# A change to a kernel

A Trainium2 kernel in raw Bass. Each change is traced through the code before it is run; then its result is given, and at the end why.

## The inputs

From the reference program:

~~~python
D_MODEL = 1024
BATCH = 1
SEQ = 1024
DEPTH = 2
DEC_BATCH = 1
DEC_SEQ = 32
PAST_LEN = 1024
CHUNK = 64
HEAD_DIM = 64
A_HEADS = 8
A_KV = 2
A_GROUP = A_HEADS // A_KV
IDX_HEADS = 4
IDX_DIM = 64
IDX_SCALE = (IDX_DIM ** -0.5) * (IDX_HEADS ** -0.5)
TOPK_MAX = 256
Q_BLOCK = 128
B_HEADS = 4
B_KV = 1
B_GROUP = B_HEADS // B_KV
WINDOW = 128
WIN_CHUNKS = WINDOW // CHUNK
M_HEADS = 4
N_MEM = 256
ROPE_THETA = 10000.0
EPS = 1e-6
A_W = A_HEADS * HEAD_DIM
B_W = B_HEADS * HEAD_DIM
M_W = M_HEADS * HEAD_DIM
MIX_W = A_W + B_W + M_W
IN_WIDTHS = (A_W, A_KV * HEAD_DIM, A_KV * HEAD_DIM, IDX_HEADS * IDX_DIM, IDX_DIM, IDX_HEADS,
             B_W, B_KV * HEAD_DIM, B_KV * HEAD_DIM, M_W, MIX_W)
IN_W = sum(IN_WIDTHS)
kernel_name = "hybrid_stream_dsa_swa_sink_mem_step"
_drawn_inputs = setup_inputs
def setup_inputs(seed: int = 0) -> dict:
    key = jax.random.key(seed)
    ks = jax.random.split(key, 18)
    f32 = jnp.float32
    nrm = lambda k, shape, scale: (jax.random.normal(k, shape, f32) * scale).astype(f32)
    return {
        "x_prompt": nrm(ks[0], (BATCH, SEQ, D_MODEL), 1.0),
        "x_sample": nrm(ks[1], (DEC_BATCH, DEC_SEQ, D_MODEL), 1.0),
        "mem_prompt": nrm(ks[2], (BATCH, N_MEM, D_MODEL), 1.0),
        "cache_a_k": nrm(ks[3], (DEPTH, DEC_BATCH, PAST_LEN, A_KV, HEAD_DIM), 1.0),
        "cache_a_v": nrm(ks[4], (DEPTH, DEC_BATCH, PAST_LEN, A_KV, HEAD_DIM), 1.0),
        "cache_idx_k": nrm(ks[5], (DEPTH, DEC_BATCH, PAST_LEN, IDX_DIM), 1.0),
        "cache_swa_k": nrm(ks[6], (DEPTH, DEC_BATCH, WINDOW, B_KV, HEAD_DIM), 1.0),
        "cache_swa_v": nrm(ks[7], (DEPTH, DEC_BATCH, WINDOW, B_KV, HEAD_DIM), 1.0),
        "cache_mem_k": nrm(ks[8], (DEPTH, DEC_BATCH, N_MEM, M_HEADS, HEAD_DIM), 1.0),
        "cache_mem_v": nrm(ks[9], (DEPTH, DEC_BATCH, N_MEM, M_HEADS, HEAD_DIM), 1.0),
        "g_norm": 1.0 + nrm(ks[10], (DEPTH, D_MODEL), 0.01),
        "w_in": nrm(ks[11], (DEPTH, D_MODEL, IN_W), D_MODEL ** -0.5),
        "sink": nrm(ks[12], (DEPTH, B_HEADS), 0.5),
        "g_mem": 1.0 + nrm(ks[13], (DEPTH, D_MODEL), 0.01),
        "w_mem_kv": nrm(ks[14], (DEPTH, D_MODEL, 2 * M_W), D_MODEL ** -0.5),
        "w_out": nrm(ks[15], (DEPTH, MIX_W, D_MODEL), MIX_W ** -0.5),
        "g_final": 1.0 + nrm(ks[16], (D_MODEL,), 0.01),
    }
def setup_inputs(seed=0):
    import zlib
    import numpy as np
    out = dict(_drawn_inputs(seed))
    spreads = {}
    factors = {'g_norm': 5.248, 'sink': 8.0, 'g_mem': 5.55, 'g_final': 5.716}
    for name, (base, spread) in spreads.items():
        noise = np.random.default_rng([zlib.crc32(name.encode()), seed]).standard_normal(out[name].shape)
        drawn = base * np.exp(spread * noise) if base else spread * noise
        out[name] = __import__('jax').numpy.asarray(drawn.astype(out[name].dtype))
    for name, factor in factors.items():
        out[name] = (out[name] * factor).astype(out[name].dtype)
    return out
~~~

## The kernel

This version passes the check below. Parts that the changes do not touch are left out, as marked.

~~~python
from contextlib import ExitStack
import concourse.bass as bass
from concourse import mybir
ALU = mybir.AluOpType
ACT = mybir.ActivationFunctionType
F32 = mybir.dt.float32
BF16 = mybir.dt.bfloat16
U32 = mybir.dt.uint32
I32 = mybir.dt.int32
AX_X = mybir.AxisListType.X
P = 128
D_MODEL = 1024
KD = D_MODEL // P
SEQ, DEC, PAST, N_MEM, DEPTH = 1024, 32, 1024, 256, 2
CHUNK, HD = 64, 64
NT = SEQ // P
SMP = NT
TILES = NT + 1
NTOK = SEQ + DEC
ROWS = [P] * NT + [DEC]
A_HEADS, A_KV, IDX_HEADS, B_HEADS, M_HEADS = 8, 2, 4, 4, 4
TOPK = min(256, SEQ // 4)
# ... lines 23 to 26 left out
NEG = -3.0e38
C_AQ, C_AK, C_AV, C_IQ, C_IK, C_IW, C_BQ, C_BK, C_BV, C_MQ, C_GATE, C_END = (
    0, 512, 640, 768, 1024, 1088, 1092, 1348, 1412, 1476, 1732, 2756)
R_IQ, R_AK, R_IK, R_BQ, R_BK, R_END = 0, 256, 384, 512, 768, 896
NKEYS = [P * (t + 1) for t in range(NT)] + [PAST + DEC]
KEY_OFF = [sum(NKEYS[:t]) for t in range(TILES + 1)]
SEARCHED = [t for t in range(TILES) if NKEYS[t] > TOPK]
NS = len(SEARCHED)
SLOT = [0, 2, 1, 3]
# ... lines 36 to 39 left out
THIRD = NTOK // 3
# ... lines 41 to 44 left out
def keys_of(item):
    t, kind, _ = item
    return NKEYS[t] if kind == "A" else N_MEM if kind == "M" else P if t == 0 else 2 * P if t < SMP else P + DEC
def groups_of(item):
    n = keys_of(item)
    blocks = [(b, min(P, n - b * P)) for b in range(-(-n // P))]
    at_once = P // ROWS[item[0]]
    if item[1] == "M":
        pairs = [(0, 1), (2, 3)] if at_once == 1 else [range(4)]
        return [[(h, b, w) for h in heads for b, w in blocks] for heads in pairs]
    whole = [blk for blk in blocks if blk[1] == P]
# ... lines 56 to 63 stand in the diff
    return -(-min(NKEYS[ITEMS[i][0]], 1024) // 512)
def ends_scores(i, j):
# ... lines 66 to 71 left out
def scores_by_batch(first, last):
    at, early = [[] for _ in range(last[len(ITEMS) - 1] + 1)], []
    for i in range(1, len(ITEMS)):
        units, before = score_steps(i), buffer_of(i)[1]
# ... lines 76 to 82 left out
def attention_steps():
    plan = batches()
    first, last = {}, {}
    for b, groups in enumerate(plan):
        for i, _ in groups:
            first.setdefault(i, b)
            last[i] = b
    early, scores = scores_by_batch(first, last)
# ... lines 91 to 106 left out
        done = t and (kind == "M" or ((kind, kv) == ("A", 1) and q == score_steps(q[1])[-1]))
# ... lines 108 to 118 left out
    steps, waiting, mixes = [("EXTRA",)] + early, [], []
    for b, groups in enumerate(plan):
# ... lines 121 to 130 left out
        steps += waiting
        waiting = [d for q in scores[b] for d in divisors(q)]
    steps += mixes + waiting + products(plan[-1])
    return steps + [s for t, c in ((NT - 1, 1), (SMP, 0)) for s in (("OUT", t, c), ("ADD", t, c))]
def scalar_order(steps):
    order, scores, last = [], [], None
    for s in steps:
# ... lines 138 to 144 stand in the diff
        last = s[0]
    return order + scores
def buffer_of(i):
# ... lines 148 to 157 stand in the diff
        steps += index[2:3]
# ... lines 159 to 168 stand in the diff
    for f in range(KD):
        if f == KD - 1:
            steps += [("QK", 0, 0)]
        steps.append(("GATE", f))
        if f == 0:
            steps.append(("QUERIES_T", SMP))
        steps += [("COUNT",)] * min(3 if f in (0, 3) else 2, SEARCH_STEPS - steps.count(("COUNT",)))
    assert steps.count(("COUNT",)) == SEARCH_STEPS
    return steps + attention_steps()
def kv_dmas(b, before):
    return sum(5 if t >= NT - 1 else 3 for t in range(b, before, 2))
# ... lines 180 to 192 left out
            a += 1
    return score, turn, att
# ... lines 195 to 203 stand in the diff
    return ROWS[n] if n < TILES else P
def turn_use(step, q=0):
    return TURN_USE[step + (("q", q),)]
def hybrid_stream_kernel(nc, x_prompt, x_sample, mem_prompt, cache_a_k, cache_a_v, cache_idx_k,
# ... lines 208 to 211 left out
    with ExitStack() as ctx:
        def sb(name, shape, dt=F32):
            return ctx.enter_context(nc.sbuf_tensor(name, shape, dt))
        first_sem = []
        def sem(name):
            s = ctx.enter_context(nc.semaphore(name))
            first_sem.append(s)
            return s
        score_ps = [ctx.enter_context(nc.psum_tensor(f"score_ps{b}", [P, 1024], F32)) for b in range(2)]
        turn_ps = [ctx.enter_context(nc.psum_tensor(f"turn_ps{b}", [P, 4, P], F32)) for b in range(2)]
        out_a_ps = ctx.enter_context(nc.psum_tensor("out_a_ps", [P, 4, P], F32))
        out_bm_ps = ctx.enter_context(nc.psum_tensor("out_bm_ps", [P, 4, P], F32))
# ... lines 224 to 229 stand in the diff
        sink_sb = sb("sink_sb", [P, B_HEADS])
        sumsq = sb("sumsq", [P, 16])
# ... lines 232 to 239 left out
        iqT = query_mem[:, 0:2 * NTOK].rearrange("p (j n) -> p j n", j=2)
        ikT = query_mem[:, 2 * NTOK:2 * NTOK + 2080]
# ... lines 242 to 252 left out
        bias = sb("bias", [P, KEY_OFF[TILES]])
        iw = sb("iw", [P, TILES, IDX_HEADS])
        iw_abs = sb("iw_abs", [P, TILES, IDX_HEADS])
        iw_sign = sb("iw_sign", [P, TILES, IDX_HEADS])
# ... lines 257 to 263 left out
        relu_sb = [work[:, 1056 * b:1056 * (b + 1)] for b in range(2)]
# ... lines 265 to 271 left out
        index_relu = [prob_bm[b][:, :] for b in range(2)]
        signs = [work[:, 3648 + 528 * c:4176 + 528 * c].bitcast(BF16) for c in range(len(BY_ACT))]
        cache_k_sb = work[:, 3648:4672].rearrange("p (b n) -> p b n", b=NT)
        cache_i_sb = work[:, 4672:5696].rearrange("p (b n) -> p b n", b=NT)
# ... lines 276 to 279 left out
        gate_w0 = work[:, 6720:7744].rearrange("p (k n) -> p k n", k=KD)
        extra_sb = sb("extra_sb", [DEC, 2, 4 * DEC])
# ... lines 282 to 288 stand in the diff
        found, bit, trial, flips, kept = (sb(n, [P, NS], U32) for n in ("found", "bit", "trial", "flips", "kept"))
        count, quota, margin, least, need = (sb(n, [P, NS]) for n in ("count", "quota", "margin", "least", "need"))
# ... lines 291 to 293 left out
        last_loaded = [sem(f"last_loaded{t}") for t in range(TILES)]
# ... lines 295 to 312 left out
        mem_stored = sem("mem_stored")
        rope_done = sem("rope_done")
# ... lines 315 to 321 stand in the diff
        gate_stored = [sem(f"gate_stored{b}") for b in range(2)]
        neg_top_done = sem("neg_top_done")
        prob_done = sem("prob_done")
        pv_done = sem("pv_done")
        inv_made = [sem(f"inv_made_{s}") for s in ("a", "bm")]
        divided = sem("divided")
        norm_written = [sem(f"norm_written_{s}") for s in ("a", "bm")]
        norm_loaded = [sem(f"norm_loaded_{s}") for s in ("a", "bm")]
        gate_scaled = [sem(f"gate_scaled_{s}") for s in ("a", "bm")]
# ... lines 331 to 334 left out
        dve_seq = sem("dve_seq")
        pool_seq = sem("pool_seq")
        layer_sems = list(first_sem)
        class Order:
            def __init__(self, eng, s):
                self.eng, self.sem, self.n = eng, s, 0
            def link(self, ins):
                self.n += 1
                ins.then_inc(self.sem, 1)
                self.eng.wait_ge(self.sem, self.n)
        def scores_made(eng, step):
            eng.wait_ge(score_full, SCORE_USE[step] + 1)
        def scores_taken(eng, step):
            u = SCORE_USE[step]
            eng.wait_ge(score_free[u % 2], u // 2 + 1)
        def turn_made(eng, step, q=0):
            eng.wait_ge(turn_full, turn_use(step, q) + 1)
        def turn_taken(eng, step, q=0):
# ... lines 353 to 363 stand in the diff
            b, is_a = buffer_of(i)[0], ITEMS[i][1] == "A"
            return (prob_a if is_a else prob_bm)[b], top[b + 2 * is_a], neg_top[b + 2 * is_a]
        def sum_cols(i, j):
# ... lines 367 to 369 left out
            return 8 + 4 * (j // 2) + j % 2 + (0 if kind == "B" else 2)
        def gate_banks(f):
            ps = score_ps[SCORE_USE[("GATE", f)] % 2]
# ... lines 373 to 383 left out
        def rope_rows(ops, eng, x, w, heads, r, t, seq, before, done):
            half = HD // 2
            def table(c0, c1):
                return rope_sb[0:r, t:t + 1, c0:c1].broadcast_to([r, heads, c1 - c0])
            if t:
                eng.wait_ge(done, t)
            ops.tensor_tensor(w[:, :, 0:half], x[:, :, half:HD], table(HD, HD + half), ALU.mult).then_inc(seq, 1)
            ops.tensor_tensor(w[:, :, half:HD], x[:, :, 0:half], table(HD + half, 2 * HD), ALU.mult
                              ).then_inc(seq, 1)
            eng.wait_ge(seq, before + 2)
            ops.tensor_tensor(x, x, table(0, HD), ALU.mult).then_inc(seq, 1)
            eng.wait_ge(seq, before + 3)
            ops.tensor_tensor(x, x, w, ALU.add).then_inc(done, 1)
        with nc.Block() as block:
            @block.sync
            def _(sp):
                sp.dma_start(rope_sb[:, 0:NT, :], rope_table[0:SEQ, :].rearrange("(t p) c -> p t c", p=P)
                             ).then_inc(rope_loaded, 16)
                sp.dma_start(rope_sb[0:DEC, SMP, :], rope_table[SEQ:NTOK, :]).then_inc(rope_loaded, 16)
                sp.wait_ge(rope_loaded, 32)
            @block.gpsimd
# ... lines 405 to 414 stand in the diff
                pool.wait_ge(start_made, 2)
                nc.gpsimd.affine_select(out=ident[:, :], in_=ident[:, :], compare_op=ALU.not_equal, fill=1.0,
                                        base=0, pattern=[[-1, P]], channel_multiplier=1).then_inc(start_made, 1)
                pool.wait_ge(start_made, 3)
                nc.gpsimd.memset(window_mask[0:CHUNK, 2 * P - CHUNK:], NEG).then_inc(start_made, 1)
                pool.wait_ge(start_made, 4)
                nc.gpsimd.memset(window_mask[CHUNK:P, 0:CHUNK], NEG).then_inc(start_made, 1)
                pool.wait_ge(start_made, 5)
        for layer in range(DEPTH):
            with nc.Block() as block:
                @block.sync
                def _(sp):
                    def w_cols(slot, c0, c1):
                        sp.dma_start(w_slot[slot][:, :, 0:c1 - c0],
                                     w_in[layer, :, c0:c1].rearrange("(k p) n -> p k n", p=P)
                                     ).then_inc(w_loaded[slot], 16)
# ... lines 431 to 521 left out
                    for f in range(KD):
                        scores_taken(sp, ("GATE", f))
                        for u in range(gate_stores(f)):
                            rows, block, half = slice(0, P), f, slice(0, P)
                            if f < 4:
                                rows = slice(HD * u, HD * (u + 1))
                                block, g = (2 * f + u) % 4, (2 * f + u) // 4
                                half = slice(HD * g, HD * (g + 1))
# ... lines 530 to 533 left out
                    def tile_load(t):
                        if t < 2:
                            for b in range(2):
                                sp.wait_ge(gate_stored[b], 16 * sum(gate_stores(f) for f in range(b, KD, 2)))
# ... lines 538 to 540 left out
                        for tile, rows in x_parts(t, layer):
                            sp.dma_start(tile, rows).then_inc(x_loaded[t % 2], 16)
                        sp.dma_start(gate_sb[t % 2][:, :, 0:ROWS[t]],
                                     gate_dram[:, :, t * P:t * P + ROWS[t]].rearrange("f p n -> p f n")
                                     ).then_inc(gate_loaded[t % 2], 16)
# ... lines 546 to 555 stand in the diff
                            src = rows[4 * u:4 * u + 4, :].rearrange("(a k) q -> a k q", a=1)
                            sp.dma_start(norm_sb[HD * u:HD * (u + 1), 4 * bm:4 * bm + 4, 0:r],
                                         src.broadcast_to([HD, 4, r])).then_inc(norm_loaded[bm], 16)
                    def x_store(t):
                        for c in range(2 if t < SMP else 1):
                            scores_taken(sp, ("OUT", t, c))
                        for tile, rows in x_parts(t):
                            sp.dma_start(rows, tile).then_inc(x_stored[t % 2], 16)
# ... lines 564 to 573 left out
                    for b in range(2):
                        sp.wait_ge(x_stored[b], 16 * sum(len(x_parts(t)) for t in range(b, TILES, 2)))
                        sp.wait_ge(kv_stored[b], 16 * kv_dmas(b, TILES))
                    sp.wait_ge(mem_stored, 16 * 6)
                @block.tensor
                def _(pe):
# ... lines 580 to 605 left out
                    for step in STEPS:
# ... lines 607 to 658 left out
                        elif kind == "GATE":
# ... lines 660 to 666 left out
                            at = P * (f % 4)
                            w = w_slot[f // 4][:, :, at:at + P] if f else gate_w0
                            for c, o in enumerate(gate_banks(f)):
                                for k in range(KD):
                                    last = nc.tensor.matmul(o, w[:, k, :], hT_v[:, k, THIRD * c:THIRD * (c + 1)],
                                                            start=(k == 0), stop=(k == KD - 1))
                            last.then_inc(score_full, 1)
                        elif kind == "KEYS_T":
                            t = step[1]
                            pe.wait_ge(rope_done, t + 1)
                            part = [raw[t % 2][0:ROWS[t], P * j:P * (j + 1)] for j in range(7)]
# ... lines 678 to 701 stand in the diff
                            pe.wait_ge(query_roped, t + 1)
                            part = [query_raw[t % 2][0:ROWS[t], P * j:P * (j + 1)] for j in range(6)]
                            turn(step, 0, part[0:4])
                            turn(step, 1, part[4:6])
                        elif kind == "EXTRA":
                            out = score_buffer(step)
                            for h in range(A_HEADS):
                                g, j = h // 4, h % 4
                                last = nc.tensor.matmul(out[0:DEC, 512 * g + DEC * j:512 * g + DEC * (j + 1)],
# ... lines 711 to 713 left out
                            last.then_inc(score_full, 1)
                        elif kind == "QK":
                            i, j = step[1:]
                            t, what, g = ITEMS[i]
# ... lines 718 to 722 left out
                            if what == "A":
                                c, head = 512 * (j % chunks_of(i)), 2 * g + j // chunks_of(i)
                                k0, w = (0 if t < SMP else SEQ) + c, min(512, NKEYS[t] - c)
# ... lines 726 to 804 left out
                def _(act):
                    def scores(step):
                        u = SCORE_USE[step]
                        act.wait_ge(score_full, u + 1)
                        return score_ps[u % 2], score_free[u % 2]
# ... lines 810 to 814 left out
                    for step in scalar_order(STEPS):
# ... lines 816 to 857 left out
                        elif kind == "KEYS":
# ... lines 859 to 861 left out
                            if t >= 2:
                                turn_made(act, ("KEYS_T", t - 2), 1)
                                act.wait_ge(kv_stored[b], 16 * kv_dmas(b, t))
                            second = 512 - C_IK
                            def put(dst, c0, c1):
                                if t == SMP:
                                    slot, at = (0, c0 - C_AK) if c1 <= C_IK else (1, c0 - C_IK)
# ... lines 869 to 886 left out
                            ins.then_inc(free, 1)
                        elif kind == "KEYS_T":
                            t = step[1]
                            r = ROWS[t]
                            bank, free = turned(step, 1)
                            nc.scalar.copy(bqT[:, :, t * P:t * P + r], bank[:, 0:2, 0:r])
# ... lines 893 to 917 stand in the diff
                            ps, free = scores(step)
                            if t >= 2:
                                turn_made(act, ("QUERIES_T", t - 2), 1)
                            src = ([ps[DEC * j:DEC * (j + 1), 0:256] for j in range(3)] if t == SMP else
                                   [ps[0:r, 256 * j:256 * (j + 1)] for j in range(3)])
# ... lines 923 to 926 left out
                            ins.then_inc(free, 1)
                        elif kind == "QUERIES_T":
                            t = step[1]
                            r = ROWS[t]
                            bank, free = turned(step, 0)
                            nc.scalar.copy(aqT[:, :, t * P:t * P + r], bank[:, :, 0:r]).then_inc(free, 1)
                            bank, free = turned(step, 1)
                            nc.scalar.copy(mqT[:, :, t * P:t * P + r], bank[:, 0:2, 0:r]).then_inc(free, 1)
                        elif kind == "GATE":
                            f = step[1]
                            _, free = scores(step)
                            if f >= 2:
                                act.wait_ge(gate_stored[f % 2], 16 * sum(gate_stores(e) for e in range(f % 2, f, 2)))
                            for c, o in enumerate(gate_banks(f)):
                                ins = nc.scalar.activation(gate_raw[f % 2][:, THIRD * c:THIRD * (c + 1)], o, ACT.Silu)
                            ins.then_inc(free, 1)
                        elif kind == "QK":
                            i, j = step[1:]
                            t, what, _ = ITEMS[i]
                            r = ROWS[t]
                            prob, _, neg_b = item_buffers(i)
                            if not ends_scores(i, j):
                                continue
                            act.wait_ge(neg_top_done, QK_DONE.index((i, j)) + 1)
                            if what == "A":
                                pair = j // chunks_of(i)
                                for u in range(A_KV):
                                    head, neg = 2 * u + pair, neg_b[0:r, 2 * pair + u:2 * pair + u + 1]
                                    p, col = prob[0:r, 1056 * head:1056 * head + NKEYS[t]], sum_cols(i, head)
                                    ins = nc.scalar.activation(p, p, ACT.Exp, bias=neg, scale=SM_SCALE,
                                                               accum_out=sums[t % 2][0:r, col:col + 1])
# ... lines 958 to 976 stand in the diff
                            w, n = group[0][2], r * len(group)
                            bank, free = turned(step)
                            if a >= 4:
                                act.wait_ge(pv_done, a - 3)
                            nc.scalar.copy(prob_t[a % 4][0:w, 0:n], bank.rearrange("p k n -> p (k n)")[0:w, 0:n]).then_inc(free, 1)
                @block.gpsimd
                def _(pool):
                    for step in STEPS:
                        kind = step[0]
                        if kind == "SQUARE":
# ... lines 987 to 989 left out
                            nc.gpsimd.tensor_scalar(meansq[0:r, n:n + 1], sumsq[0:r, n:n + 1], 1.0 / D_MODEL, EPS,
                                                    ALU.mult, ALU.add).then_inc(mean_done, 1)
# ... lines 992 to 1001 left out
                        elif kind == "GATE_SCALE":
# ... lines 1003 to 1005 left out
                            pool.wait_ge(norm_loaded[bm], 32 * t)
                            nc.gpsimd.tensor_tensor(gate_sb[t % 2][:, k, 0:r], gate_sb[t % 2][:, k, 0:r],
                                                    norm_sb[:, k, 0:r], ALU.mult).then_inc(gate_scaled[bm], 1)
                @block.vector
                def _(dve):
                    order = Order(dve, dve_seq)
                    link = order.link
                    def signal(ins, s, value):
                        ins.then_inc(s, 1)
                        dve.wait_ge(s, value)
                    def scores(step):
                        u = SCORE_USE[step]
                        dve.wait_ge(score_full, u + 1)
                        return score_ps[u % 2], score_free[u % 2]
# ... lines 1020 to 1099 left out
                    for step in STEPS:
                        kind = step[0]
                        if kind == "SQUARE":
# ... lines 1103 to 1105 left out
                            nc.vector.tensor_scalar(x_sb[n % 2][0:r, :], x_sb[n % 2][0:r, :], rstd[0:r, n:n + 1], None,
                                                    ALU.mult).then_inc(x_normed, 1)
                        elif kind == "NORM":
# ... lines 1109 to 1112 left out
                            for q in range(2):
# ... lines 1114 to 1117 left out
                                nc.vector.tensor_tensor(dst, bank[:, :, 0:r], g.broadcast_to([P, 4, r]), ALU.mult
                                                        ).then_inc(free, 1)
# ... lines 1120 to 1133 left out
                        elif kind == "KEYS_T":
                            t = step[1]
                            r = ROWS[t]
                            bank, free = turned(step, 0)
                            k0 = t * P if t < SMP else SEQ + PAST
                            nc.vector.tensor_copy(iqT[:, :, t * P:t * P + r], bank[:, 0:2, 0:r])
# ... lines 1140 to 1163 stand in the diff
                                    link(nc.vector.memset(s, 0.0))
                                    link(nc.vector.memset(s[0:CHUNK, NKEYS[t] - CHUNK:], NEG))
# ... lines 1166 to 1168 left out
                        elif kind == "QK":
                            i, j = step[1:]
                            t, what, g = ITEMS[i]
                            r = ROWS[t]
                            prob, top_b, neg_b = item_buffers(i)
                            ps, free = scores(step)
                            if j == 0 and buffer_of(i)[1] is not None:
                                probs_turned(dve, buffer_of(i)[1])
                            if what == "A":
                                pair, c = j // chunks_of(i), j % chunks_of(i)
                                n, k0, at, top_at = NKEYS[t], KEY_OFF[t], 512 * c, 2 * pair
                                w = min(512, n - at)
                                for u in range(A_KV):
                                    col, head = top_at + u, 1056 * (2 * u + pair)
# ... lines 1183 to 1190 left out
                                if n > 1024:
                                    at, c = 1024, 0
                                    for u in range(A_KV):
                                        col, head = top_at + u, 1056 * (2 * u + pair)
                                        ins = nc.vector.tensor_tensor_reduce(
                                            prob[0:r, head + at:head + n],
                                            extra_sb[:, u, DEC * (2 * g + pair):DEC * (2 * g + pair + 1)],
                                            bias[0:r, k0 + at:k0 + n], 1.0, top_b[0:r, 4 + col:5 + col],
                                            ALU.add, ALU.max, top_b[0:r, col:col + 1])
                                    link(ins)
                                nc.vector.tensor_scalar(neg_b[0:r, top_at:top_at + 2],
                                                        top_b[0:r, 4 * c + top_at:4 * c + top_at + 2], -SM_SCALE, None,
# ... lines 1203 to 1218 stand in the diff
                                                                    op0=ALU.mult, op1=ALU.max))
                                link(nc.vector.tensor_scalar(neg_b[0:r, :], top_b[0:r, 0:4], -1.0, None, ALU.mult))
                                nc.vector.tensor_tensor(sink_arg[t % 2][0:r, :], sink_sb[0:r, :], neg_b[0:r, :], ALU.add
                                                        ).then_inc(neg_top_done, 1)
                            else:
                                nc.vector.tensor_scalar(neg_b[0:r, :], top_b[0:r, 0:4], -SM_SCALE, None, ALU.mult
                                                        ).then_inc(neg_top_done, 1)
                        elif kind == "EXTRA":
                            ps, free = scores(step)
                            signal(nc.vector.tensor_copy(extra_sb[:, :, :], ps[0:DEC, :].rearrange(
                                "p (g n) -> p g n", g=2)[:, :, 0:4 * DEC]), free, SCORE_USE[step] // 2 + 1)
                        elif kind == "SCALE":
                            t, bm = step[1:]
                            r, b = ROWS[t], t % 2
                            for i in [ITEMS.index((t, k, 0)) for k in "BM"] if bm else [ITEMS.index((t, "A", 1))]:
                                probs_written(dve, i, len(score_steps(i)) - 1)
                            if bm:
                                both = sums[b][0:r, 8:16].rearrange("p (u k) -> p u k", u=2)[:, :, 0:2]
# ... lines 1237 to 1245 stand in the diff
                            r, prob = ROWS[t], item_buffers(i)[0]
                            probs_written(dve, i, len(score_steps(i)) - 1)
                            cols = [sum_cols(i, slot) for slot in range(4)]
                            if what == "B":
                                for u in range(2):
                                    at = slice(cols[2 * u], cols[2 * u] + 2)
                                    ins = nc.vector.tensor_tensor(sums[t][0:r, at], sums[t][0:r, at],
                                                                  sink_exp[t][0:r, 2 * u:2 * u + 2], ALU.add)
                                link(ins)
                            for u in range(2):
                                at = slice(cols[2 * u], cols[2 * u] + 2)
                                ins = nc.vector.reciprocal(inv_sum[t][0:r, at], sums[t][0:r, at])
                            link(ins)
                            for slot in range(4):
                                at = (1056 if what == "A" else 256) * slot
# ... lines 1261 to 1264 left out
                        elif kind == "PT" and copied_by_dve(ATT_GROUP[step[1:]]):
# ... lines 1266 to 1268 left out
                            bank, free = turned(step)
                            if a >= 4:
                                dve.wait_ge(pv_done, a - 3)
                            nc.vector.tensor_copy(prob_t[a % 4][0:w, 0:n], bank.rearrange("p k n -> p (k n)")[0:w, 0:n]).then_inc(free, 1)
# ... lines 1273 to 1357 left out
    half = HD // 2
# ... lines 1359 to 1363 left out
def kernel(**inputs):
# ... lines 1365 to 1370 left out
    for name in _INS:
        a = _np.ascontiguousarray(inputs[name])
        arrays[f"in_{name}_dram"] = a
        args.append(nc.dram_tensor(f"in_{name}_dram", a.shape, _mybir.dt.from_np(a.dtype), kind="ExternalInput").ap())
    table = rope_constants()
    arrays["rope_table_dram"] = table
    args.append(nc.dram_tensor("rope_table_dram", table.shape, F32, kind="ExternalInput").ap())
    args.append(nc.dram_tensor("x_scratch", (NTOK, D_MODEL), F32, kind="Internal").ap())
    args.append(nc.dram_tensor("gate_scratch", (KD, P, NTOK), F32, kind="Internal").ap())
    args.append(nc.dram_tensor("norm_scratch", (2, 2, 8, P), F32, kind="Internal").ap())
    for i, shape in enumerate(_OUTS):
        args.append(nc.dram_tensor(f"out_{i}_dram", shape, F32, kind="ExternalOutput").ap())
# ... lines 1383 to 1385 left out
~~~

## The check

Each version is built for the chip and then run in the instruction-level simulator with its race detector on. The run must end, and the outputs must be finite and agree with the reference within bounds. A version can fail by a data race, a semaphore race, a deadlock, NaN or inf, wrong values, a read of memory that it has not written, or a refusal by the build. The simulator fills memory that was never written with NaN and refuses most reads of bytes that still belong to an earlier tile. The race detector takes semaphore waits and drains, with what follows from them, as order. Queue order serves between TensorE's matmuls and transposes, except in the row-tile case below; on another engine it does not order a compute instruction's write after an earlier compute instruction's read, whatever the distance. It also counts as data races, when nothing orders them, two engines on one PSUM bank and 32-partition quadrant, reads included; two matmuls from different row tiles of one tiling mode into one bank and quadrant; and two Pool instructions in which different Q7 cores both read or both write the same 16 partitions, the cores being counted from each operand's start partition. A wait on an engine's compute instruction covers its earlier compute instructions. Most reads of SBUF or PSUM bytes last written under another tensor's name are refused, padding included.

## Change 1, to the kernel above

~~~diff
--- before.py
+++ after.py
@@ -56,8 +56,6 @@
     parts = [whole[k:k + at_once] for k in range(0, len(whole), at_once)] + [[blk] for blk in blocks if blk[1] < P]
     order = range(4) if item[1] == "A" else (0, 2, 1, 3)
     return [[(h, b, w) for b, w in part for h in order] for part in parts]
-def reads_scores(item):
-    return item[1] == "M" or (item[1] == "B" and item[0] == SMP)
 def score_steps(i):
     return [("QK", i, j) for j in range(2 * chunks_of(i) if ITEMS[i][1] == "A" else 1)]
 def chunks_of(i):
@@ -138,7 +136,7 @@
         if last == "PT" != s[0]:
             order += scores
             scores = []
-        if s[0] == "QK" and s[1] and not reads_scores(ITEMS[s[1]]):
+        if s[0] == "QK" and s[1]:
             scores.append(s)
         else:
             order.append(s)
@@ -148,10 +146,12 @@
     same = [n for n, it in enumerate(ITEMS) if (it[1] == "A") == (ITEMS[i][1] == "A")]
     at = same.index(i)
     return at % 2, same[at - 2] if at >= 2 else None
+def index_steps(t):
+    return [("INDEX", t, hp, c) for hp in range(IDX_HEADS // 2) for c in range(-(-NKEYS[t] // 512))]
 def plan():
     steps = [("SQUARE", 0), ("SQUARE", 1), ("NORM", 0), ("NORM", 1)]
     for t in range(TILES):
-        index = [("INDEX", t - 2, h) for h in range(IDX_HEADS) if t - 2 in SEARCHED]
+        index = index_steps(t - 2) if t - 2 in SEARCHED else []
         steps += [("SQUARE", t + 2), ("KEYS", t)] + index[0:1] + [("NORM", t + 2)] + index[1:2]
         if t:
             steps.append(("KEYS_T", t - 1))
@@ -159,10 +159,11 @@
         if t >= TILES - CACHE_GROUPS:
             steps.append(("CACHE", t - TILES + CACHE_GROUPS))
         steps += index[3:4] + [("ROPE", t)]
-    steps += [("INDEX", NT - 1, h) for h in range(IDX_HEADS)] + [("KEYS_T", SMP)]
+    steps += index_steps(NT - 1) + [("KEYS_T", SMP)]
+    last = index_steps(SMP)
     for h, filler in enumerate([("QUERIES", 0), ("MEM", 0), ("MEM", 1)]):
-        steps += [filler, ("INDEX", SMP, h)]
-    steps.append(("INDEX", SMP, IDX_HEADS - 1))
+        steps += [filler] + last[2 * h:2 * h + 2]
+    assert len(last) == 6
     steps += [("TOPK",), ("MEM_T", 0), ("MEM_T", 1)]
     for t in range(1, TILES):
         steps += [("QUERIES", t), ("QUERIES_T", t - 1)] + [("COUNT",)] * 2
@@ -195,9 +196,12 @@
 ITEMS = item_list()
 STEPS = plan()
 SCORE_USE, TURN_USE, ATT_GROUP = numbered(STEPS)
+INDEX_STEPS = [s for s in STEPS if s[0] == "INDEX"]
 QK_DONE = [s[1:] for s in STEPS if s[0] == "QK" and ends_scores(*s[1:])]
 def copied_by_dve(a):
     return a % 5 in (1, 3)
+def norm_writes(t):
+    return sum(-(-ROWS[n] // 32) for n in range(1, t + 1))
 def gate_stores(f):
     return 2 if f < 4 else 1
 def norm_rows(n):
@@ -224,6 +228,7 @@
         ident = sb("ident", [P, P])
         rope_sb = sb("rope_sb", [P, TILES, 128])
         window_mask = sb("window_mask", [P, 2 * P])
+        no_mask = sb("no_mask", [P, 2 * P])
         half_neg = sb("half_neg", [P, 16])
         one = sb("one", [P, 1])
         gamma = sb("gamma", [P, 2, KD])
@@ -282,7 +287,8 @@
         sums = [sb(f"sums{b}", [P, 16]) for b in range(2)]
         sink_exp = [sb(f"sink_exp{b}", [P, B_HEADS]) for b in range(2)]
         sink_arg = [sb(f"sink_arg{b}", [P, B_HEADS]) for b in range(2)]
-        inv_sum = [sb(f"inv_sum{b}", [P, 16]) for b in range(2)]
+        inv_sum = [sb(f"inv_sum{b}", [P, 32]) for b in range(2)]
+        inv_turned = [[sb(f"inv_turned{b}_{bm}", [P, 32]) for bm in range(2)] for b in range(2)]
         norm_sb = sb("norm_sb", [P, KD, P])
         top = [sb(f"top{b}", [P, 8]) for b in range(4)]
         neg_top = [sb(f"neg_top{b}", [P, 4]) for b in range(4)]
@@ -315,7 +321,6 @@
         kv_stored = [sem(f"kv_stored{b}") for b in range(2)]
         iw_done = sem("iw_done")
         score_added = sem("score_added")
-        extra_free = sem("extra_free")
         trial_ready = sem("trial_ready")
         act_counted = sem("act_counted")
         query_roped = sem("query_roped")
@@ -353,11 +358,7 @@
             g = turn_use(step, q)
             eng.wait_ge(turn_free[g % 2], g // 2 + 1)
         def probs_written(eng, i, j):
-            if reads_scores(ITEMS[i]):
-                scores_taken(eng, ("QK", i, j))
-            else:
-                before = QK_DONE[:QK_DONE.index((i, j)) + 1]
-                eng.wait_ge(prob_done, sum(not reads_scores(ITEMS[n]) for n, _ in before))
+            eng.wait_ge(prob_done, QK_DONE.index((i, j)) + 1)
         def probs_turned(eng, i):
             turn_made(eng, ("PT", i, len(groups_of(ITEMS[i])) - 1))
         def item_buffers(i):
@@ -405,10 +406,13 @@
             def _(pool):
                 nc.gpsimd.memset(ident[:, :], 0.0).then_inc(start_made, 1)
                 nc.gpsimd.memset(half_neg[:, :], -0.5)
+                nc.gpsimd.memset(no_mask[:, :], 0.0)
                 nc.gpsimd.memset(one[:, :], 1.0)
                 nc.gpsimd.memset(iw[:, :, :], 0.0)
                 nc.gpsimd.memset(sumsq[:, :], 1.0)
                 nc.gpsimd.memset(count[:, :], 0.0)
+                for b in range(2):
+                    nc.gpsimd.memset(inv_sum[b][:, :], 0.0)
                 for i, t in enumerate(SEARCHED):
                     nc.gpsimd.memset(quota[:, i:i + 1], float(2 * TOPK - NKEYS[t]) if t in BY_ACT else float(TOPK))
                 nc.gpsimd.memset(window_mask[:, :], 0.0).then_inc(start_made, 1)
@@ -546,10 +550,10 @@
                     def norm_turn(t, bm):
                         r, rows = ROWS[t], norm_dram[t % 2, bm, :, 0:ROWS[t]]
                         sp.wait_ge(inv_made[bm], t)
-                        with nc.allow_non_contiguous_dma("a head's sums lie one to a partition"):
-                            sp.dma_start(rows.rearrange("c q -> q c"), inv_sum[t % 2][0:r, 8 * bm:8 * bm + 8]
+                        for q in range(0, r, 32):
+                            sp.dma_start(rows[:, q:q + 32], inv_turned[t % 2][bm][q + 8 * bm:q + 8 * bm + 8, :]
                                          ).then_inc(norm_written[bm], 16)
-                        sp.wait_ge(norm_written[bm], 16 * t)
+                        sp.wait_ge(norm_written[bm], 16 * norm_writes(t))
                         if t >= 2:
                             sp.wait_ge(gate_scaled[bm], t - 1)
                         for u in range(2):
@@ -678,24 +682,19 @@
                             turn(step, 0, part[0:4])
                             turn(step, 1, part[4:7])
                         elif kind == "INDEX":
-                            t, h = step[1:]
-                            if h == 0:
+                            t, hp, c = step[1:]
+                            if (hp, c) == (0, 0):
                                 turn_taken(pe, ("KEYS_T", t), 0)
                                 if t == SMP:
                                     turn_taken(pe, ("KEYS_T", t), 1)
-                            r, half, k0 = ROWS[t], HD * (h % 2), 0 if t < SMP else SEQ
+                            r, k0 = ROWS[t], (0 if t < SMP else SEQ) + 512 * c
+                            w = min(512, NKEYS[t] - 512 * c)
                             out = score_buffer(step)
-                            q = iqT[half:half + HD, h // 2, t * P:t * P + r]
-                            for c in range(0, NKEYS[t], 512):
-                                w = min(512, NKEYS[t] - c)
-                                if c < 1024:
-                                    o = out[0:r, c:c + w]
-                                else:
-                                    if h:
-                                        pe.wait_ge(extra_free, h)
-                                    o = out_bm_ps[0:r, 0, 0:w]
-                                last = nc.tensor.matmul(o, q, ikT[half:half + HD, k0 + c:k0 + c + w],
-                                                        start=True, stop=True)
+                            for u in range(2):
+                                half = slice(HD * u, HD * (u + 1))
+                                last = nc.tensor.matmul(out[0:r, 512 * u:512 * u + w],
+                                                        iqT[half, hp, t * P:t * P + r],
+                                                        ikT[half, k0:k0 + w], start=True, stop=True)
                             last.then_inc(score_full, 1)
                         elif kind == "QUERIES_T":
                             t = step[1]
@@ -893,25 +892,17 @@
                             k0 = t * P if t < SMP else SEQ + P
                             nc.scalar.copy(bkT[:, k0:k0 + r], bank[:, 2, 0:r]).then_inc(free, 1)
                         elif kind == "INDEX":
-                            t, h = step[1:]
-                            r, n = ROWS[t], NKEYS[t]
-                            u = IDX_HEADS * SEARCHED.index(t) + h
+                            t, hp, c = step[1:]
+                            r, w, u = ROWS[t], min(512, NKEYS[t] - 512 * c), INDEX_STEPS.index(step)
                             ps, free = scores(step)
                             act.wait_ge(iw_done, t + 1)
-                            relu = (index_relu if t < SMP else relu_sb)[u % 2]
-                            if (t, h) == (SMP, 0):
-                                for b in range(2):
-                                    act.wait_ge(kv_stored[b], 16 * kv_dmas(b, TILES))
                             if u >= 2:
-                                act.wait_ge(score_added, u - 1)
-                            scale = iw_abs[0:r, t, h:h + 1]
-                            ins = nc.scalar.activation(relu[0:r, 0:min(n, 1024)], ps[0:r, 0:min(n, 1024)],
-                                                       ACT.Relu, scale=scale)
+                                act.wait_ge(score_added, 2 * (u - 1))
+                            for k in range(2):
+                                at = slice(512 * k, 512 * k + w)
+                                ins = nc.scalar.activation(index_relu[u % 2][0:r, at], ps[0:r, at], ACT.Relu,
+                                                           scale=iw_abs[0:r, t, 2 * hp + k:2 * hp + k + 1])
                             ins.then_inc(free, 1)
-                            if n > 1024:
-                                ins = nc.scalar.activation(relu[0:r, 1024:n], out_bm_ps[0:r, 0, 0:n - 1024],
-                                                           ACT.Relu, scale=scale)
-                                ins.then_inc(extra_free, 1)
                         elif kind == "QUERIES":
                             t = step[1]
                             r, b = ROWS[t], t % 2
@@ -958,19 +949,14 @@
                                 ins.then_inc(prob_done, 1)
                                 continue
                             w = keys_of(ITEMS[i])
-                            direct = reads_scores(ITEMS[i])
-                            if direct:
-                                ps, free = scores(step)
-                                if buffer_of(i)[1] is not None:
-                                    probs_turned(act, buffer_of(i)[1])
                             if what == "B":
                                 nc.scalar.activation(sink_exp[t % 2][0:r, :], sink_arg[t % 2][0:r, :], ACT.Exp)
                             for slot in range(4):
                                 at, col = slice(256 * slot, 256 * slot + w), sum_cols(i, slot)
-                                ins = nc.scalar.activation(prob[0:r, at], ps[0:r, at] if direct else prob[0:r, at],
+                                ins = nc.scalar.activation(prob[0:r, at], prob[0:r, at],
                                                            ACT.Exp, bias=neg_b[0:r, slot:slot + 1], scale=SM_SCALE,
                                                            accum_out=sums[t % 2][0:r, col:col + 1])
-                            ins.then_inc(free if direct else prob_done, 1)
+                            ins.then_inc(prob_done, 1)
                         elif kind == "PT" and not copied_by_dve(ATT_GROUP[step[1:]]):
                             a, r = ATT_GROUP[step[1:]], ROWS[ITEMS[step[1]][0]]
                             group = groups_of(ITEMS[step[1]])[step[2]]
@@ -1140,24 +1126,25 @@
                             nc.vector.tensor_copy(akT[:, k0:k0 + r], bank[:, 2, 0:r])
                             nc.vector.tensor_copy(ikT[:, k0:k0 + r], bank[:, 3, 0:r]).then_inc(free, 1)
                         elif kind == "INDEX":
-                            t, h = step[1:]
-                            r, n = ROWS[t], NKEYS[t]
-                            u = IDX_HEADS * SEARCHED.index(t) + h
-                            if n > 1024:
-                                dve.wait_ge(extra_free, h + 1)
-                            else:
-                                scores_taken(dve, step)
-                            s, rl = bias[0:r, KEY_OFF[t]:KEY_OFF[t] + n], (index_relu if t < SMP else relu_sb)[u % 2][0:r, 0:n]
-                            sign = iw_sign[0:r, t, h:h + 1]
-                            if h == 0:
-                                ins = nc.vector.tensor_scalar(s, rl, sign, None, ALU.mult)
-                            else:
-                                ins = nc.vector.scalar_tensor_tensor(out=s, in0=rl, scalar=sign, in1=s,
-                                                                     op0=ALU.mult, op1=ALU.add)
-                            signal(ins, score_added, u + 1)
-                            if h == IDX_HEADS - 1 and t < SMP:
-                                link(nc.vector.memset(s[0:CHUNK, n - CHUNK:n], NEG))
+                            t, hp, c = step[1:]
+                            r, n, u = ROWS[t], NKEYS[t], INDEX_STEPS.index(step)
+                            w = min(512, n - 512 * c)
+                            scores_taken(dve, step)
+                            s = bias[0:r, KEY_OFF[t] + 512 * c:KEY_OFF[t] + 512 * c + w]
+                            for k in range(2):
+                                rl = index_relu[u % 2][0:r, 512 * k:512 * k + w]
+                                sign = iw_sign[0:r, t, 2 * hp + k:2 * hp + k + 1]
+                                if (hp, k) == (0, 0):
+                                    ins = nc.vector.tensor_scalar(s, rl, sign, None, ALU.mult)
+                                else:
+                                    ins = nc.vector.scalar_tensor_tensor(out=s, in0=rl, scalar=sign, in1=s,
+                                                                         op0=ALU.mult, op1=ALU.add)
+                                signal(ins, score_added, 2 * u + k + 1)
+                            if hp == IDX_HEADS // 2 - 1 and 512 * c + w == n and t < SMP:
+                                link(nc.vector.memset(s[0:CHUNK, w - CHUNK:w], NEG))
                         elif kind == "TOPK":
+                            for b in range(2):
+                                dve.wait_ge(kv_stored[b], 16 * kv_dmas(b, TILES))
                             for t in range(TILES):
                                 if t not in SEARCHED:
                                     s = bias[:, KEY_OFF[t]:KEY_OFF[t + 1]]
@@ -1203,16 +1190,14 @@
                                                         ALU.mult).then_inc(neg_top_done, 1)
                                 continue
                             w = keys_of(ITEMS[i])
-                            if reads_scores(ITEMS[i]):
-                                s4 = ps[0:r, :].rearrange("p (h n) -> p h n", h=4)[:, :, 0:w]
-                                link(nc.vector.tensor_reduce(top_b[0:r, 0:4], s4, AX_X, ALU.max))
-                            else:
-                                for slot in range(4):
-                                    at = slice(256 * slot, 256 * slot + w)
-                                    ins = nc.vector.tensor_tensor_reduce(
-                                        prob[0:r, at], ps[0:r, at], window_mask[0:r, 2 * P - w:2 * P],
-                                        1.0, -3.4e38, ALU.add, ALU.max, top_b[0:r, slot:slot + 1])
-                                signal(ins, free, SCORE_USE[step] // 2 + 1)
+                            masked = what == "B" and t < SMP
+                            mask = window_mask[0:r, 2 * P - w:2 * P] if masked else no_mask[0:r, 0:w]
+                            for slot in range(4):
+                                at = slice(256 * slot, 256 * slot + w)
+                                ins = nc.vector.tensor_tensor_reduce(
+                                    prob[0:r, at], ps[0:r, at], mask, 1.0, -3.4e38, ALU.add, ALU.max,
+                                    top_b[0:r, slot:slot + 1])
+                            signal(ins, free, SCORE_USE[step] // 2 + 1)
                             if what == "B":
                                 link(nc.vector.scalar_tensor_tensor(out=top_b[0:r, 0:4], in0=top_b[0:r, 0:4],
                                                                     scalar=SM_SCALE, in1=sink_sb[0:r, :],
@@ -1237,9 +1222,10 @@
                                 link(nc.vector.tensor_tensor(both, both, sink_exp[b][0:r, :].rearrange(
                                     "p (u k) -> p u k", u=2), ALU.add))
                             if t >= 3:
-                                dve.wait_ge(norm_written[bm], 16 * (t - 2))
+                                dve.wait_ge(norm_written[bm], 16 * norm_writes(t - 2))
                             at = slice(8 * bm, 8 * bm + 8)
-                            nc.vector.reciprocal(inv_sum[b][0:r, at], sums[b][0:r, at]).then_inc(inv_made[bm], 1)
+                            link(nc.vector.reciprocal(inv_sum[b][0:r, at], sums[b][0:r, at]))
+                            signal(nc.vector.transpose(inv_turned[b][bm][0:r, :], inv_sum[b][0:r, :]), inv_made[bm], t)
                         elif kind == "DIVIDE":
                             i = step[1]
                             t, what, _ = ITEMS[i]
~~~

### Trace

1. Diff, in order.
- `reads_scores` is removed, and `scalar_order` now holds every QK of items above 0.
- `index_steps(t)` splits INDEX by head pair `hp` and 512-key chunk `c`; `plan` is rewired and `INDEX_STEPS` added.
- `norm_writes` is added.
- `no_mask` [P,256] is added, `inv_sum` widens to 32, and four `inv_turned` [P,32] appear.
- `extra_free` is removed, and `probs_written` always uses `prob_done`.
- Pool start memsets are added.
- `norm_turn` stores from `inv_turned` in 32-token pieces.
- INDEX changes on PE, ACT and DVE, and the `kv_stored` wait moves from ACT to DVE TOPK.
- ACT exp always reads `prob`, and DVE QK always writes `prob`.
- SCALE gains a link and a transpose.

2. Index plan. `SEARCHED` is t=2..8. Chunk counts are 1 for t=2,3 (384, 512 keys), 2 for t=4..7 (640 to 1024) and 3 for SMP (1056). Steps per tile are 2, 2, 4, 4, 4, 4, 6, in total 26. Inside the loop the slices reach `index[3:4]`, and tiles up to 6 have at most 4 steps. Tile 7 is added whole. SMP uses `last[0:2]`, `[2:4]`, `[4:6]`, and the assert of 6 holds. No step is lost. KEYS_T(t-2) sits in the previous trip, before INDEX(t-2).

3. PE INDEX. Could two row tiles meet in one bank? `out[0:r, 512 * u:...]` puts u=0 (partitions 0-63 of `iqT`/`ikT`) in columns 0..511, which is one bank, and u=1 (partitions 64-127) in 512..1023, the next. The PSUM page of the Trainium skill makes a bank 512 fp32, so they are disjoint. A later step reuses the buffer only through `score_buffer`, whose lines are left out but unchanged. Head 2*hp+u lies at half u, column hp, as the old `h // 2` had it. For SMP c=2: k0=1024+1024=2048, w=32, ending at 2080, the width of `ikT`. The wait on KEYS_T at (0,0) stands ahead of the later steps on the same queue.

4. ACT and DVE INDEX semaphores. Step u=0: DVE signals 1, then 2. ACT at u=2 waits `2 * (u - 1)`=2, so step 0's reads of `index_relu[0]` are over. Middle u=12 waits 22, the end of step 10. Last u=25 waits 48, the end of step 23. DVE enters by `scores_taken`, incremented by the second activation, which covers the first. The buffer needs 1024 columns, the width the old tile 7 used. Under `(hp, k) == (0, 0)` each chunk is first overwritten, then three heads are added, each after a completed signal.

5. The NEG memset. For t=4 the last chunk has c=1, w=128, and `s[0:64, 64:128]` is keys 576..639. It runs once, at hp=1. For t=7, w=512 gives keys 960..1023. These equal the old addresses.

6. Moved `kv_stored` wait. SMP relu no longer writes `relu_sb` in `work`, so ACT does not need the wait for that write. Could a later writer have leaned on it? DVE waits at TOPK before its work there. ACT COUNT work depends on DVE trials, by the names `trial_ready` and `act_counted`, though those lines are left out. GATE comes after COUNT. MEM steps fell after the old wait; where their staging lies is in left-out lines, and nothing printed shows an overlap with the stored rows. The old MEM steps ran among SMP relu writes, so staging outside `work[0:2112]` is implied. This remains a residual risk. SP issues those stores without needing TOPK, as the old earlier wait already required, so no cycle appears.

7. QK data path. For M, w=256 and `no_mask[0:r, 0:256]` is zeros; for B at SMP, w=160. B with t<SMP keeps `window_mask`. The PSUM columns `256 * slot` match the old four-way rearrange. The destination is guarded by `probs_turned` at j==0. `signal(ins, free, SCORE_USE//2+1)` waits for the last reduce, so `top_b` is complete before the -SM_SCALE multiply. ACT exp starts after `neg_top_done`, issued after that signal, so `prob` is written. One increment of `free` per use remains: ACT's direct increment is gone.

8. `prob_done` counts. Every QK_DONE step now increments it once: the A branch as before, B and M through `ins.then_inc(prob_done, 1)`. `probs_written` expects index+1. `scalar_order` holds every QK of items 1 and up in FIFO order and item 0 passes at once, so the sequence equals QK_DONE order.

9. Could holding M deadlock ACT? The list is flushed when a PT run ends. A deadlock would need PT(i) in the run immediately after QK(i). A and windowed B items already went through the same holding, and `scores_by_batch` places all by `score_steps` and `buffer_of` without distinguishing kinds in its printed lines. Divisors are put in `waiting`, emitted a batch later, after the PT run. PE no longer depends on ACT to free M's PSUM. The placement lines are left out; the printed ones show no cycle.

10. SCALE. `inv_sum` columns 0..31 are zeroed at start by Pool ahead of the `start_made` memset and the block's end, so the transpose reads no unwritten bytes. `link` orders reciprocal before transpose. The signal on `inv_made[bm]` to t orders the transpose before the next reciprocal. The Vector page of the skill says the transpose works on independent 32×32 blocks: block q puts `inv_sum[q+i, j]` at partition q+j, column i. Reading partitions q+8bm..+8 gives columns 8bm..8bm+7 for tokens q..q+31, stored to `rows[:, q:q+32]`. Shapes are [8,32] on both sides. SMP has r=32, one block.

11. `norm_written`. Each full tile makes 4 DMAs, SMP 1. SP waits 64 at t=1, 256 at t=4, 16*29=464 at t=8, each before issuing the next tile's stores on that bm, so partial counts of a later DMA cannot fill it. DVE at t=3 waits 64, covering tile 1's reads of `inv_turned[1][bm]`; at t=8 it waits 384, tiles 1..6. The DMA page warns about in-flight DMAs sharing a semaphore; here SP awaits the full total before it issues the next tile's stores on it.

12. Space. Growth is 1024+128*2/2*... corrected: `no_mask` 1024 bytes, `inv_sum` 2*64=128, `inv_turned` 4*128=512, in total 1664 bytes per partition. The full total cannot be formed.

13. Weighing. No certain fault was met. The riskiest new access is the SP store from `inv_turned`, closed by `signal(nc.vector.transpose(...), inv_made[bm], t)` and by the `norm_writes(t - 2)` wait. What remains possible is a race around the moved `kv_stored` wait or a cycle in the ACT order. The forecast is a pass.

Verdict before the run: it passes the check (chance of passing: 77 in 100).

### Result

The version passed the check. It also gave the right result on a Trainium2 chip.

## Why change 1 passed

A near version failed with a data race:

~~~text
RaceCondition: Single-core race (core 0)
WRITE(inv_sum0) without proper synchronization with prior op READ(inv_sum0) which is DVE instruction #1199, but this WRITE is only synchronized with DVE instructions through #1198.
Prior Instruction I-5686 : DVE StreamTranspose wait:S[dve_seq]>=489 out=[dt.float32@inv_turned0_1_set:[[32, 32], [1, 32]]] in=[dt.float32@inv_sum0_set:[[32, 32], [1, 32]]]  update:S[inv_made_bm]++1
Current Instruction I-5689 : DVE Reciprocal wait:S[norm_written_a]>=384 out=[dt.float32@inv_sum0_set:[[32, 32], [1, 8]]] in=[dt.float32@sums0_set:[[16, 32], [1, 8]]]  update:S[dve_seq]++1
~~~

From that version to this one:

~~~diff
--- before.py
+++ after.py
@@ -1226,5 +1226,5 @@
                             at = slice(8 * bm, 8 * bm + 8)
                             link(nc.vector.reciprocal(inv_sum[b][0:r, at], sums[b][0:r, at]))
-                            nc.vector.transpose(inv_turned[b][bm][0:r, :], inv_sum[b][0:r, :]).then_inc(inv_made[bm], 1)
+                            signal(nc.vector.transpose(inv_turned[b][bm][0:r, :], inv_sum[b][0:r, :]), inv_made[bm], t)
                         elif kind == "DIVIDE":
                             i = step[1]
~~~

The likeliest break is in SCALE. `nc.vector.transpose(inv_turned[b][bm][0:r, :], inv_sum[b][0:r, :])` reads all 32 columns of `inv_sum[b]`, while each `reciprocal` writes the 8 columns at `slice(8 * bm, 8 * bm + 8)`. The other `bm` of the same tile therefore overwrites bytes that the earlier transpose reads. The `norm_written[bm]` wait does not cover that read, since it counts only the stores up to tile `t - 2`.

The passing version wraps the transpose in `signal(..., inv_made[bm], t)`, which increments and then waits on the Vector queue. The near version had only `.then_inc(inv_made[bm], 1)`.

Its message shows the pair. The StreamTranspose into `inv_turned0_1` reads `inv_sum0` over 32 columns, and the Reciprocal then writes 8 columns of `inv_sum0` after waiting for `norm_written_a>=384`. That is `16 * norm_writes(6)`, the wait of tile 8 with `bm` 0. The Reciprocal was ordered only through #1198, and the transpose was #1199.

The rule comes from the check's text: on an engine other than TensorE, queue order does not order a compute instruction's write after an earlier compute instruction's read. The count closes too: each `bm` has one SCALE per tile from 1, so waiting for value `t` waits for this transpose.

The trace in hindsight. Step 10 decided it: it says the signal "orders the transpose before the next reciprocal", the order the near version lacked. Step 13 calls the SP store the riskiest access and cites the same line. For that store the increment and SP's `inv_made` wait suffice; the added Vector wait protects the reciprocal.

Step 6 is false in "GATE comes after COUNT": `plan` appends COUNT steps after each GATE while any remain, and 16 COUNT steps come before the first GATE. The recounted totals of 26 INDEX steps, 464, 384 and 1664 bytes hold.

Steps 3, 6 and 9 rested on left-out lines. The pass settles, for the simulator, the doubts about the moved `kv_stored` wait and about a cycle in the ACT order.

To carry over. When a Vector instruction reads a whole tile of which later instructions on the same queue rewrite a slice, check for a wait on the reader's own completion before the rewrite, and check that a wait on another semaphore really covers that reader.
